# A change to a kernel

A Trainium2 kernel in raw Bass for eight cores. Each change is traced through the code before it is run; then its result is given, and at the end why.

## The inputs

From the reference program:

~~~python
D_MODEL = 1024
BATCH = 2
SEQ = 8192
DEPTH = 2
N_MEM = 256
D_A = D_MODEL // 2
D_B = D_MODEL // 2
A_KERNEL = 31
B_KERNEL = 3
D_EVEN_IN = 2 * D_A + 3 * D_B
CHUNK = 128
C_GROUPS = 8
D_C = D_MODEL
C_GROUP_DIM = D_C // C_GROUPS
XA_HEADS = 4
XA_HEAD_DIM = D_MODEL // XA_HEADS
D_FF = ((8 * D_MODEL // 3 + 255) // 256) * 256
N_EVEN = (DEPTH + 1) // 2
N_ODD = DEPTH // 2
RMS_EPS = 1e-6
LN_EPS = 1e-5
kernel_name = 'hybrid_conv_sgu_memxattn_encoder'
def setup_inputs(seed: int = 0) -> dict:
    key = jax.random.key(seed)
    ks = iter(jax.random.split(key, 40))
    def nrm(shape, scale):
        return jax.random.normal(next(ks), shape, jnp.float32) * scale
    def gain(shape):
        return 1.0 + 0.1 * jax.random.normal(next(ks), shape, jnp.float32)
    D = D_MODEL
    return {
        'x': nrm((BATCH, SEQ, D), 1.0),
        'mem': nrm((BATCH, N_MEM, D), 1.0),
        'g_mix': gain((DEPTH, D)),
        'g_xattn': gain((DEPTH, D)),
        'g_mem': gain((DEPTH, D)),
        'g_ffn': gain((DEPTH, D)),
        'g_final': gain((D,)),
        'ev_w_in': nrm((N_EVEN, D, D_EVEN_IN), D ** -0.5),
        'ev_a_conv_w': nrm((N_EVEN, A_KERNEL, D_A), A_KERNEL ** -0.5),
        'ev_a_conv_b': nrm((N_EVEN, D_A), 0.02),
        'ev_a_ln_g': gain((N_EVEN, D_A)),
        'ev_a_ln_b': nrm((N_EVEN, D_A), 0.02),
        'ev_b_conv_w': nrm((N_EVEN, B_KERNEL, D_B), B_KERNEL ** -0.5),
        'ev_b_conv_b': nrm((N_EVEN, D_B), 0.02),
        'ev_w_out': nrm((N_EVEN, D_A + D_B, D), (D_A + D_B) ** -0.5),
        'od_w_in': nrm((N_ODD, D, 2 * D_C), D ** -0.5),
        'od_c_ln_g': gain((N_ODD, D_C)),
        'od_c_ln_b': nrm((N_ODD, D_C), 0.02),
        'od_w_s': nrm((N_ODD, C_GROUPS, CHUNK, CHUNK), CHUNK ** -0.5),
        'od_b_s': gain((N_ODD, C_GROUPS, CHUNK)),
        'od_w_out': nrm((N_ODD, D_C, D), D_C ** -0.5),
        'xa_w_q': nrm((DEPTH, D, D), D ** -0.5),
        'xa_w_k': nrm((DEPTH, D, D), D ** -0.5),
        'xa_w_v': nrm((DEPTH, D, D), D ** -0.5),
        'xa_w_o': nrm((DEPTH, D, D), D ** -0.5),
        'ffn_w_gate': nrm((DEPTH, D, D_FF), D ** -0.5),
        'ffn_w_up': nrm((DEPTH, D, D_FF), D ** -0.5),
        'ffn_w_down': nrm((DEPTH, D_FF, D), D_FF ** -0.5),
    }
~~~

## The kernel

This version passes the check below. Parts that the changes do not touch are left out, as marked.

~~~python
import numpy as np
import concourse.bass as bass
import concourse.mybir as mybir
from contextlib import ExitStack
from concourse.bass_utils import run_bass_kernel_spmd
F32 = mybir.dt.float32
BF16 = mybir.dt.bfloat16
AF = mybir.ActivationFunctionType
ALU = mybir.AluOpType
NCORES = 8
D = 1024
KC = 8
SEQ = 8192
TCORE = 2048
TH = 1024
NHALF = 2
TT = 512
# ... lines 18 to 23 stand in the diff
NS = 8
WSLOT = 2048
RMS_EPS = 1e-6
# ... lines 27 to 31 left out
NPH = 8
CPB = 128 // NPH
NG = 512 // CPB
ML = TH // NPH
ME = ML + 4
# ... lines 37 to 39 left out
L0, XA0, FF0, L1, XA1, FF1 = range(6)
GCOL = {L0: V_GMIX, XA0: V_GXA, FF0: V_GFFN, L1: V_GMIX + 8, XA1: V_GXA + 8, FF1: V_GFFN + 8}
class Tally:
# ... lines 43 to 45 left out
    def up(self, sem, *key, by=1):
        self.count[sem] = self.count.get(sem, 0) + by
        self.moment[(sem,) + key] = self.count[sem]
        return self.sems[sem], by
    def at(self, sem, *key):
        if self.known is None:
            return self.sems[sem], 1
        return self.sems[sem], self.known[(sem,) + key]
SEMS = """init diag mask vec cab wt mst sgbd ws xh sq sum ln rstd nT nTh memn av ag sig aext bh bc bt bext
# ... lines 55 to 61 stand in the diff
    def __init__(self, nc):
        self.nc = nc
        self.off = SB_BASE
        self.hbm()
        self.sbuf()
        self.ps = [nc.alloc_psum_tensor(f"ps{i}", [128, TT], F32) for i in range(8)]
    def sb(self, name, shape, dtype):
        n = 4 if dtype == F32 else 2
        for s in shape[1:]:
            n *= s
        off = (self.off + 31) // 32 * 32
        t = self.nc.alloc_sbuf_tensor_at(name, list(shape), dtype, offset=off)
        self.off = off + n
        assert self.off <= SB_LIMIT, (name, self.off)
        return t
    def hbm(self):
# ... lines 78 to 84 stand in the diff
        self.convw = din("convw", [128, NG * NSH * NPH])
        self.aD = self.nc.dram_tensor("aD", [2, NPH, 128, 2 * ME], BF16, kind="Internal").ap()
        self.od_w_s = din("od_w_s", [128, 8, 128])
        self.ev_w_in = din("ev_w_in", [D * 2560])
        self.ev_w_out = din("ev_w_out", [D * D])
# ... lines 90 to 96 left out
    def sbuf(self):
        sb = self.sb
        self.hb = [sb(f"hT{i}", [128, KC, TT], F32) for i in range(4)]
        h_end, self.off = self.off, self.off - 2 * KC * TT * 4
        self.wmx = [sb(f"wmx{i}", [128, 4, NSH, 128], BF16) for i in range(4)]
# ... lines 102 to 109 stand in the diff
        wt_off = (self.off + 31) // 32 * 32
        self.wt = sb("wt", [128, NG * NSH * NPH], BF16)
        self.mask = sb("mask", [128, CPB], BF16)
# ... lines 113 to 121 left out
        self.rs = [sb(f"rs{i}", [128, TT], F32) for i in range(2)]
# ... lines 123 to 125 left out
        g_end, self.off = self.off, self.off - 8 * 128 * 4
        self.kT = sb("kT", [128, 4, NMEM], BF16)
        self.vT = sb("vT", [128, 4, NMEM], BF16)
        assert self.off == g_end
        self.small = sb("small", [128, 16], F32)
        self.epsc = sb("epsc", [128, 2], F32)
# ... lines 132 to 137 stand in the diff
        self.aP = sb("aP", [128, 2, 8, 2, ME], BF16)
        a2, self.off = self.off, a1
        self.yB = sb("yB", [128, 4, TH], BF16)
        self.off = a2
        self.b_ext = sb("b_ext", [128, 4, XROWS], BF16)
# ... lines 143 to 145 left out
        self.off = w0 + 2 * 4 * NSH * 128 * 2
        self.yA = sb("yA", [128, 4, NPH, ML], BF16)
        assert self.off <= u_end
        self.off = u0
# ... lines 150 to 152 left out
        l1_end, self.off = self.off, u0
# ... lines 154 to 156 left out
        self.off = u0
        self.hid = sb("hid", [128, FC, TH], BF16)
        self.off = max(self.off, l1_end)
        rsn1 = sb("rsn1", [128, TT], F32)
        self.sqacc = sb("sqacc", [128, TT], F32)
        self.off = max(self.off, u_end)
        self.rsn = [sb("rsn0", [128, TT], F32), rsn1]
        self.sqf = []
        for i, o in enumerate((wt_off, diag_off)):
            self.off = o
            self.sqf.append(sb(f"sqf{i}", [128, TT], F32))
def weight_plan(m):
    plan = []
    def slab(name, w, c0, cw, kc, done):
# ... lines 171 to 182 stand in the diff
    def attention(l):
        for s in range(2):
            slab(("k", l, s), m.xa_w["k"][l], s * 512, 512, KC, ("kp", l, s, 3))
            slab(("v", l, s), m.xa_w["v"][l], s * 512, 512, KC, ("kv", l, s, 3))
# ... lines 187 to 209 left out
    place, held, i = {}, [None] * NS, 0
# ... lines 211 to 215 left out
        before = [x for x in dict.fromkeys(held[s:s + n]) if x is not None]
        place[name] = (s, cw, kc, src, before)
# ... lines 218 to 220 left out
class Program:
# ... lines 222 to 224 left out
        self.up, self.at = self.tally.up, self.tally.at
        self.slabs = weight_plan(m)
        self.place = {}
# ... lines 228 to 233 left out
    def slab(self, *name):
        s, cw, kc = self.slabs[name][:3]
        return self.m.wbuf[:, s * WSLOT:s * WSLOT + kc * cw].rearrange("p (k c) -> p k c", c=cw)
# ... lines 237 to 242 left out
    def load(self, e, *name):
        s, cw, kc, src, before = self.slabs[name]
        for done in before:
            e.wait_ge(*self.at(*done))
        e.dma_start(out=self.m.wbuf[:, s * WSLOT:s * WSLOT + kc * cw], in_=src).then_inc(*self.up(f"w{s}", name, by=16))
    def bank(self, e, name, end, hold=False):
# ... lines 249 to 257 left out
        self.place[name] = b
# ... lines 259 to 261 left out
    def temp(self, e, name, end, of=4):
# ... lines 263 to 286 left out
    def group(self, e, name, end, pairs, n=TT, split=None, ready=None):
        ps = self.bank(e, name, end)
        out = ps[:, 0:n] if split is None else ps[:, 0:n].rearrange("p (a b) -> p a b", a=split)
        for i, (l, r) in enumerate(pairs):
            for moment in ready[i] if ready is not None else ():
                e.wait_ge(*self.at(*moment))
            ins = e.matmul(out, lhsT=l, rhs=r, start=(i == 0), stop=(i == len(pairs) - 1))
        ins.then_inc(*self.up(*name))
# ... lines 295 to 319 left out
    def pe_square_sums(self, e, key, ks, n=TT):
        m = self.m
        for k in ks:
            if k == 0:
                self.bank(e, ("sum",) + key, ("ln",) + key, hold=True)
            q = m.sq[self.pe_sq % 4]
            self.pe_sq += 1
            e.wait_ge(*self.at("sq", *key, k))
            e.matmul(self.psum("sum", *key)[:, 0:n], lhsT=m.ones[:, :], rhs=q[:, 0:n], start=(k == 0),
                     stop=(k == KC - 1)).then_inc(*self.up("sum", *key, k))
            if k == KC - 1:
                self.bank_held.discard(self.place[("sum",) + key])
    def pe_total(self, e, p, h, step):
# ... lines 333 to 335 left out
        if u < 2 and s == 11:
            ps = self.bank(e, ("tot", p, h, u), ("tln", p, h, u), hold=True)
# ... lines 338 to 340 left out
    def pe_l0(self, e, h):
        m, up, at = self.m, self.up, self.at
        first = h == 0
        def project(kind, end, slab, jl, j, tt, fresh=False):
            self.first_use(e, *slab)
# ... lines 346 to 356 stand in the diff
            project("av", "aext", slab, j % 2, j, tt, fresh=(j == 0))
        def a_gate(j, tt):
            slab = ("ga" if j < 2 else "gb", h)
            project("ag", "sig", slab, j % 2, j, tt)
        def conv(u):
            e.wait_ge(*at(f"ar{u}", h))
            for x in range(4):
                q = 4 * u + x
                e.wait_ge(*at("wmd" if q == 7 and not first else "wm", h, q, 3))
                w = self.wm_of(h, q)
                ps = self.bank(e, ("conv", h, q), ("ac", h, q))
                for gl in range(4):
                    for d in range(NSH):
                        ins = e.matmul(ps[:, gl * ML:(gl + 1) * ML],
                                       lhsT=m.aP[:, u, 4 * (x % 2) + gl, x // 2, d:d + ML],
                                       rhs=w[:, gl, d, :], start=(d == 0), stop=(d == NSH - 1))
                ins.then_inc(*up("conv", h, q))
        def back(j, hq):
            ps = self.bank(e, ("back", h, j, hq), ("yA", h, j, hq))
            for i in range(4):
                if j == 0:
                    e.wait_ge(*at("acn", h, 4 * hq + i))
                ins = e.transpose(ps[:, i * ML:(i + 1) * ML], m.ac[:, 4 * hq + i, j * 128:(j + 1) * 128], m.ident[:, :])
            ins.then_inc(*up("back", h, j, hq))
# ... lines 381 to 393 stand in the diff
            self.pe_square_sums(e, ("x", 1), (0,))
            a_gate(3, 0)
            self.pe_square_sums(e, ("x", 1), range(1, 8))
# ... lines 397 to 403 left out
        for j in range(4):
            a_value(j, 1)
            if not first and j == 3:
                self.pe_square_sums(e, ("mem", 0), (6, 7), NMEM)
# ... lines 408 to 421 stand in the diff
                conv(0)
        if first:
            conv(0)
        conv(1)
        e.wait_ge(*at("diag", 3))
# ... lines 427 to 433 stand in the diff
                    back(0, j - 1)
                    back(1, j - 1)
                project("gb", "yB", ("b", h), j, j, tt)
# ... lines 437 to 439 left out
        nxt = (("x", 2), ("x", 3)) if first else (("r", 0), ("r", 1))
        steps = ((0,), (1, 2), (3, 4), (5, 6), (7,))
        for n in range(16):
            tt, mc = divmod(n, 8)
            self.first_use(e, "o", h, mc // 4)
            w, c = self.slab("o", h, mc // 4), slice((mc % 4) * 128, (mc % 4 + 1) * 128)
            pairs = [(w[:, 4 + j, c], self.ph(self.yBq(j), tt)) for j in range(4)]
            pairs += [(w[:, j, c], self.ph(m.yA[:, j, :, :], tt)) for j in range(4)]
            ready = [[("yB", h, j, tt)] for j in range(4)] + [[("yA", h, j, 1)] for j in range(4)]
# ... lines 449 to 459 stand in the diff
        m, up, at = self.m, self.up, self.at
        p = (XA0, XA1)[l]
        step = 0
        def memory(kind, slab, s, total=False):
            nonlocal step
            self.wait_slab(e, slab, l, s)
# ... lines 466 to 472 left out
        def query_keys(s):
            self.wait_slab(e, "q", l, s)
            w = self.slab("q", l, s)
            for c in range(KC):
                ps = self.bank(e, ("qkp", l, s, c), ("qkd" if c % 2 else "qka", l, s, c))
                for j in range(4):
                    if c == 0:
                        e.wait_ge(*at("kvc", l, s, "kp", j))
                    ins = e.matmul(ps[:, (j // 2) * NMEM:(j // 2 + 1) * NMEM], lhsT=w[:, j, c * 128:(c + 1) * 128],
                                   rhs=m.kT[:, j, :], start=(j % 2 == 0), stop=(j % 2 == 1))
                ins.then_inc(*up("qkp", l, s, c))
        def values_out(s):
            self.wait_slab(e, "ao", l, s)
            w = self.slab("ao", l, s)
            for i in range(8):
                hl, mc, dh = i // 4, i // 2 % 2, i % 2
                self.group(e, ("vop", l, s, i), ("vod" if dh else "voa", l, s, i),
                           [(m.vT[:, j, mc * 128:(mc + 1) * 128], w[:, j, dh * 512:(dh + 1) * 512])
                            for j in (2 * hl, 2 * hl + 1)],
                           ready=[[("kvc", l, s, "kv", j)] for j in (2 * hl, 2 * hl + 1)] if i % 4 == 0 else None)
        def scores(hh, tt):
            nonlocal step
            for mc in range(2):
                kk = 2 * hh + mc
                ready = self.normed(p, h, tt) if hh == 0 and mc == 0 else [[] for k in range(KC)]
# ... lines 498 to 500 left out
                self.group(e, ("scr", l, h, hh, tt, mc), ("exp", l, h, hh, tt, mc),
                           [(m.qk[:, k, kk * 128:(kk + 1) * 128], m.nT[:, k, self.tok(tt)]) for k in range(KC)],
                           ready=ready)
# ... lines 504 to 506 left out
        def normalizer(hh, tt):
            self.group(e, ("ssm", l, h, hh, tt), ("sln", l, h, hh, tt),
                       [(m.ones[:, :], m.pT[:, k, self.tok(tt)]) for k in (2 * hh, 2 * hh + 1)],
                       ready=[[("exp", l, h, hh, tt, mc)] for mc in range(2)])
        if h == 0:
            if l == 0:
                e.wait_ge(*at("memn", KC - 1, 1))
# ... lines 514 to 540 left out
        for n in range(16):
            tt, mc = divmod(n, 8)
            ready = [[("pTm", l, h, k // 2, tt, k % 2)] if mc == 0 else [] for k in range(KC)]
# ... lines 544 to 555 left out
    def pe_ff(self, e, l, h):
        m, up, at = self.m, self.up, self.at
        p = (FF0, FF1)[l]
        step = 0
        for s in range(6):
            wg, wu = self.slab("fg", l, h, s), self.slab("fu", l, h, s)
            for tt in range(NTT):
                for fl in range(4 if s < 5 else 2):
                    f, c = 4 * s + fl, slice(fl * 128, (fl + 1) * 128)
                    self.first_use(e, "fg", l, h, s)
                    self.group(e, ("gate", l, h, f, tt), ("silu", l, h, f, tt),
                               [(wg[:, k, c], m.nT[:, k, self.tok(tt)]) for k in range(KC)],
                               ready=self.normed(p, h, tt) if f == 0 else None)
# ... lines 569 to 578 left out
        for n, (s, tt) in enumerate(order):
            self.first_use(e, "fd", l, h, s)
            w = self.slab("fd", l, h, s)
            self.group(e, ("down", l, h, s, tt), ("res", p, h, tt, s),
                       [(w[:, f, :], m.hid[:, f, self.tok(tt)]) for f in range(FC)],
                       ready=[[("hid", l, h, f, tt)] for f in range(FC)] if s == 0 else None)
# ... lines 585 to 604 left out
    def pe_l1(self, e, h):
        m, up, at = self.m, self.up, self.at
        step = 0
        for tt in range(NTT):
            for cc in range(4):
                c = tt * 4 + cc
                for fh in range(2):
                    self.first_use(e, "sv", h, fh)
                    w = self.slab("sv", h, fh)
                    self.group(e, ("lv", h, c, fh), ("gel", h, c, fh),
                               [(m.nT[:, k, c * 128:(c + 1) * 128], w[:, k, :]) for k in range(KC)],
                               ready=self.normed(L1, h, tt) if cc == 0 and fh == 0 else None)
                    self.pe_total(e, L1, h, step)
                    step += 1
        for tt in range(NTT):
            for g in range(8):
                w = self.slab("su", h, g // 4)
                ps = self.bank(e, ("mix", h, tt, g), ("t1", h, tt, g))
                for cc in range(4):
# ... lines 624 to 626 left out
                    ins = e.matmul(ps[:, cc * 128:(cc + 1) * 128], lhsT=m.v_ln[:, c, g * 128:(g + 1) * 128],
                                   rhs=m.w_sT[:, g, :], start=True, stop=True)
                ins.then_inc(*up("mix", h, tt, g))
# ... lines 630 to 634 left out
        for n in range(16):
# ... lines 636 to 638 left out
            self.group(e, ("lproj", h, tt, mc), ("res", L1, h, tt, mc),
                       [(w[:, k, (mc % 4) * 128:(mc % 4 + 1) * 128], m.y[:, k, self.tok(tt)]) for k in range(KC)],
                       ready=[[("y", h, tt, k)] for k in range(KC)] if mc == 0 else None)
# ... lines 642 to 656 left out
    def act_square(self, e, key, k, src, n=TT):
        q = self.sqbuf(e, ("sum", *key, k))
        e.activation(out=q[:, 0:n], in_=src, func=AF.Square).then_inc(*self.up("sq", *key, k))
    def act_rstd(self, e, key, end, n=TT):
        m = self.m
        t = self.temp(e, ("ln",) + key, ("rstd",) + key)
        e.wait_ge(*self.at("sum", *key, KC - 1))
        e.activation(out=t[:, 0:n], in_=self.psum("sum", *key)[:, 0:n], func=AF.Ln, scale=1.0 / D,
                     bias=m.epsc[:, 0:1]).then_inc(*self.up("ln", *key))
        r = self.rsbuf(e, key, end)
        e.wait_ge(*self.at("ln", *key))
        e.activation(out=r[:, 0:n], in_=t[:, 0:n], func=AF.Exp, scale=-0.5).then_inc(*self.up("rstd", *key))
# ... lines 669 to 693 left out
    def act_l0(self, e, h):
        m, up, at = self.m, self.up, self.at
        first = h == 0
# ... lines 697 to 712 stand in the diff
                         func=AF.Sigmoid).then_inc(*up("sig", h, j, tt))
        if first:
            for k in range(KC):
# ... lines 716 to 727 stand in the diff
            gate(3, 0)
            for k in range(3, 8):
                x_square(1, k)
            self.act_rstd(e, ("x", 1), ("nT", L0, 0, 1, KC - 1))
# ... lines 732 to 735 left out
        for j in range(4):
            if not first and j == 2:
                mem_square(0)
                mem_square(1)
            gate(j, 1)
# ... lines 741 to 754 stand in the diff
                             func=AF.Copy).then_inc(*up("bt", h, j, tt))
        e.wait_ge(*at("bna", h, NPH - 1))
        e.activation(out=m.lsm[:, 16:24], in_=m.lsm[:, 0:16].rearrange("p (q two) -> p q two", two=2)[:, :, 1],
# ... lines 758 to 779 left out
        conv_bias(2, 1)
        conv_bias(3, 1)
        if first:
# ... lines 783 to 791 stand in the diff
            for tt in range(NTT):
                for k in range(KC):
                    e.wait_ge(*at("res", L0, 0, tt, k))
                    self.act_square(e, ("r", tt), k, m.hb[tt][:, k, :])
                self.act_rstd(e, ("r", tt), ("nT", XA0, 0, tt, KC - 1))
    def act_xa(self, e, l, h):
        m, up, at = self.m, self.up, self.at
        p = (XA0, XA1)[l]
        step = 0
        def memory(kind, dst, s, stat=False):
            nonlocal step
            for j in range(4):
# ... lines 804 to 806 left out
                if s == 1 and j == 0:
                    e.wait_ge(*(at("qkp", l, 0, KC - 1) if kind == "kp" else at("vop", l, 0, 7)))
                e.wait_ge(*at(kind, l, s, j))
                e.activation(out=dst[:, j, :], in_=self.psum(kind, l, s, j)[:, 0:NMEM],
                             func=AF.Copy).then_inc(*up("kvc", l, s, kind, j))
# ... lines 812 to 874 left out
    def act_ff(self, e, l, h):
        m, up, at = self.m, self.up, self.at
        p = (FF0, FF1)[l]
        step = 0
        for s in range(6):
            for tt in range(NTT):
                for fl in range(4 if s < 5 else 2):
# ... lines 882 to 886 left out
                    e.wait_ge(*at("gate", l, h, f, tt))
                    e.activation(out=t[:, :], in_=self.psum("gate", l, h, f, tt)[:, :],
                                 func=AF.Silu).then_inc(*up("silu", l, h, f, tt))
        if p == FF1 and h == 1:
            for s, tt in self.last_order():
                q = self.sqbuf(e, ("fsum", s, tt))
                e.wait_ge(*at("res", p, h, tt, s))
                e.activation(out=q[:, :], in_=m.hb[2 + tt][:, s, :], func=AF.Square).then_inc(*up("fsq", s, tt))
                if s == KC - 1:
                    t = self.temp(e, ("fln", tt), ("frs", tt))
                    e.wait_ge(*at("fsum", s, tt))
                    e.activation(out=t[:, :], in_=self.psum("fsum", tt)[:, :], func=AF.Ln, scale=1.0 / D,
                                 bias=m.epsc[:, 0:1]).then_inc(*up("fln", tt))
                    e.wait_ge(*at("fln", tt))
                    e.activation(out=m.rs[tt][:, :], in_=t[:, :], func=AF.Exp, scale=-0.5).then_inc(*up("frs", tt))
            for k in range(2):
                e.wait_ge(*at("finp", k))
                e.activation(out=m.hb[3][:, k, :], in_=m.hb[3][:, k, :], func=AF.Identity,
                             scale=m.vec[:, V_GFIN + k:V_GFIN + k + 1]).then_inc(*up("fina", k))
# ... lines 906 to 908 left out
        m, up, at = self.m, self.up, self.at
        step = 0
        for tt in range(NTT):
# ... lines 912 to 927 left out
        for tt in range(NTT):
# ... lines 929 to 935 left out
    def dve(self, e):
        m = self.m
        e.wait_ge(*self.at("init", "ident"))
        e.tensor_reduce(out=m.mask32[:, :], in_=m.ident[:, :].rearrange("p (a b) -> p b a", b=CPB),
                        axis=mybir.AxisListType.X, op=ALU.add).then_inc(*self.up("mask", 0))
# ... lines 941 to 967 left out
    def dve_scale(self, e, p, h, tt, ks):
        m = self.m
        key = ("x", 2 * h + tt) if p == L0 else ("r", tt)
        early = p == L0 or (p, h) == (XA0, 0)
        r = m.rs[self.place[("rs",) + key]] if early else m.rsn[tt]
        for k in ks:
            if k == 0:
                if self.nT_free(p, h, tt) is not None:
                    e.wait_ge(*self.at(*self.nT_free(p, h, tt)))
                e.wait_ge(*(self.at("rstd", *key) if early else self.at("trs", *((p, 0) if h else (p - 1, 1)), tt)))
            g = GCOL[p] + k
# ... lines 979 to 994 stand in the diff
        if phased:
            r, ps = r.rearrange("p (m q) -> p m q", q=NPH), ps.rearrange("p (q m) -> p m q", q=NPH)
        e.wait_ge(*self.at(*name))
        e.tensor_tensor(out=r, in0=r, in1=ps, op=ALU.add).then_inc(*self.up("res", p, h, tt, mc))
# ... lines 999 to 1009 left out
    def dve_l0(self, e, h):
        m, up, at = self.m, self.up, self.at
        first = h == 0
        def gated(j, tt):
# ... lines 1014 to 1032 stand in the diff
            for x in range(4):
                q = 4 * u + x
# ... lines 1035 to 1040 stand in the diff
                    out=m.ac[:, :, q * 64:(q + 1) * 64].rearrange("p q (g c) -> p q g c", c=CPB),
                    in0=self.psum("conv", h, q)[:, :].rearrange("p (g q c) -> p q g c", g=4, c=CPB),
                    in1=m.cab[:, q * 64:(q + 1) * 64].rearrange("p (g c) -> p g c", c=CPB).unsqueeze(1).to_broadcast(
                        [128, NPH, 4, CPB]), op=ALU.add).then_inc(*up("ac", h, q))
# ... lines 1045 to 1051 left out
        def norm(qs):
            for q in qs:
                if q == 0:
                    e.wait_ge(*at("lsm", h, 1))
                e.tensor_scalar(out=m.ac[:, q, :], in0=m.ac[:, q, :], scalar1=m.lsm[:, 2 * q:2 * q + 1],
                                scalar2=m.lsm[:, 24 + q:25 + q], op0=ALU.subtract,
                                op1=ALU.mult).then_inc(*up("acn", h, q))
        def mixed(j, tt):
            e.wait_ge(*at("gb", h, j, tt))
            e.wait_ge(*at("cvt", h, j, tt))
            e.tensor_tensor(out=self.ph(self.yBq(j), tt),
                            in0=self.psum("gb", h, j, tt)[:, :].rearrange("p (m q) -> p q m", q=NPH),
                            in1=self.tbuf("cvt", h, j, tt)[:, :].rearrange("p (m q) -> p q m", q=NPH),
                            op=ALU.mult).then_inc(*up("yB", h, j, tt))
        def memory(ks):
            r = m.rs[self.place["rs", "mem", 0]]
            for k in ks:
                if k == 0:
                    e.wait_ge(*at("rstd", "mem", 0))
                for l in range(2):
                    g = V_GMEM + l * 8 + k
                    e.scalar_tensor_tensor(out=m.memnT[:, l, k, :], in0=m.mst[:, k, :], scalar=m.vec[:, g:g + 1],
                                           in1=r[:, 0:NMEM], op0=ALU.mult, op1=ALU.mult).then_inc(*up("memn", k, l))
        if first:
# ... lines 1076 to 1084 stand in the diff
            gated(0, 0)
            self.dve_scale(e, L0, 1, 1, range(2, 8))
            for j in range(1, 4):
                gated(j, 0)
        for j in range(4):
# ... lines 1090 to 1100 stand in the diff
                conv(0)
                stats(0)
        if first:
# ... lines 1104 to 1108 left out
        for q in range(NPH):
            if q == 0:
                e.wait_ge(*at("bns", h, 1, NPH - 1))
# ... lines 1112 to 1118 left out
        for n in range(16):
            tt, mc = divmod(n, 8)
            self.dve_residual(e, L0, h, tt, mc, "oproj", h, tt, mc, phased=True)
# ... lines 1122 to 1133 stand in the diff
        m, up, at = self.m, self.up, self.at
        p = (XA0, XA1)[l]
        step = 0
        nxt = (p, 1) if h == 0 else (p + 1, 0)
        pairs = [(0, 0), (0, 2), (0, 4), (0, 6), (1, 0), (1, 2), (1, 4), (1, 6)]
# ... lines 1139 to 1166 left out
        def normalizer(hh, tt):
            r = m.rs[self.place["rs", "p", l, h, hh, tt]]
            e.wait_ge(*at("srs", l, h, hh, tt))
            for mc in range(2):
                x = m.pT[:, 2 * hh + mc, self.tok(tt)]
                e.tensor_tensor(out=x, in0=x, in1=r[:, :], op=ALU.mult).then_inc(*up("pTm", l, h, hh, tt, mc))
# ... lines 1173 to 1209 left out
    def dve_ff(self, e, l, h):
        m, up, at = self.m, self.up, self.at
# ... lines 1212 to 1214 left out
        for s in range(6):
            for tt in range(NTT):
                for fl in range(4 if s < 5 else 2):
# ... lines 1218 to 1223 left out
                    e.tensor_tensor(out=m.hid[:, f, self.tok(tt)], in0=self.psum("up", l, h, f, tt)[:, :],
                                    in1=self.tbuf("silu", l, h, f, tt)[:, :],
                                    op=ALU.mult).then_inc(*up("hid", l, h, f, tt))
# ... lines 1227 to 1232 left out
        nxt = (p, 1) if h == 0 else (p + 1, 0)
        order = self.last_order() if final else [(s, tt) for s in range(8) for tt in range(NTT)]
        for n, (s, tt) in enumerate(order):
# ... lines 1236 to 1259 left out
    def dve_l1(self, e, h):
        m, up, at = self.m, self.up, self.at
# ... lines 1262 to 1270 left out
        for tt in range(NTT):
# ... lines 1272 to 1284 left out
        for tt in range(NTT):
# ... lines 1286 to 1300 left out
        nxt = (L1, 1) if h == 0 else (XA1, 0)
# ... lines 1302 to 1306 left out
    def build_block(self, e, h, q, sem):
# ... lines 1308 to 1311 left out
        for gl in range(4):
# ... lines 1313 to 1315 left out
            e.tensor_tensor(out=w[:, gl, :, :].rearrange("p d (q c) -> p (d q) c", c=CPB),
                            in0=m.mask[:, :].unsqueeze(1).to_broadcast([128, NSH * NPH, CPB]),
                            in1=m.wt[:, c0:c0 + NSH * NPH].unsqueeze(2).to_broadcast([128, NSH * NPH, CPB]),
                            op=ALU.mult).then_inc(*self.up(sem, h, q, gl))
    def pool(self, e):
        m, up, at = self.m, self.up, self.at
# ... lines 1322 to 1331 left out
        e.dma_start(out=m.w_sT[:, :, :], in_=m.od_w_s).then_inc(*up("ws", 0, by=16))
# ... lines 1333 to 1339 left out
        e.wait_ge(*at("frs", 1))
        for k in range(2):
            x = m.hb[3][:, k, :]
            e.tensor_tensor(out=x, in0=x, in1=m.rs[1][:, :], op=ALU.mult).then_inc(*up("finp", k))
    def pool_l0(self, e, h):
        m, up, at = self.m, self.up, self.at
        first = h == 0
# ... lines 1347 to 1350 left out
        if first:
            e.wait_ge(*at("x13", 0))
            e.dma_start(out=m.wt[:, :], in_=m.convw).then_inc(*up("wt", 0, by=16))
# ... lines 1354 to 1367 left out
        if first:
# ... lines 1369 to 1371 left out
            for j in range(4):
                e.tensor_tensor(out=m.diagB[:, j, :, :], in0=m.ident[:, :].unsqueeze(1).to_broadcast([128, 3, 128]),
                                in1=m.vec[:, V_CBW + j * 3:V_CBW + (j + 1) * 3].unsqueeze(2).to_broadcast([128, 3, 128]),
                                op=ALU.mult).then_inc(*up("diag", j))
# ... lines 1376 to 1390 left out
        m, up, at = self.m, self.up, self.at
# ... lines 1392 to 1403 left out
    def sp(self, e):
        m, up, at = self.m, self.up, self.at
        def tokens(i):
# ... lines 1407 to 1417 stand in the diff
                e.dma_start(out=m.aP[:, u, :, :, :].rearrange("p g j m -> p (g j m)"),
# ... lines 1419 to 1425 stand in the diff
        e.dma_start(out=m.cab[:, :], in_=m.lnc[1, 0:512].partition_broadcast(128)).then_inc(*up("cab", 0, by=16))
# ... lines 1427 to 1434 stand in the diff
        e.dma_start(out=m.mst[:, :, :].rearrange("p k m -> p (k m)"), in_=m.mem).then_inc(*up("mst", 0, by=16))
        rearranged(1)
        e.wait_ge(*at("vop", 0, 1, 7))
        e.dma_start(out=m.sgb[:, :, :].rearrange("p g q -> p (g q)"),
                    in_=m.lnc[0, :].partition_broadcast(128)).then_inc(*up("sgbd", 0, by=16))
        for i in range(4):
            for k in range(0, KC, 2):
                if i == 3 and k == 0:
                    e.wait_ge(*at("fina", 1))
                else:
                    e.wait_ge(*at("fin", i, k + 1))
                e.dma_start(out=m.out[i, k // 2],
                            in_=m.hb[i][:, k:k + 2, :].rearrange("p k c -> p (k c)")).then_inc(*up(f"o{i}{k // 2}", 0, by=16))
# ... lines 1448 to 1485 left out
def _host_inputs(inp):
    f = lambda a: np.ascontiguousarray(np.asarray(a, np.float32))
    x = f(inp["x"])
    mem = f(inp["mem"])
# ... lines 1490 to 1532 left out
    for c in range(NCORES):
        b, s0 = c // 4, (c % 4) * TCORE
        xin = np.zeros((NHALF, D, XROWS), np.float32)
        for h in range(NHALF):
            t0 = s0 + h * TH
            xin[h, :, :TH] = x[b, t0:t0 + TH].T
            lo = max(t0 - HALO, 0)
            xin[h, :, TH + HALO - (t0 - lo):TH + HALO] = x[b, lo:t0].T
            hi = min(t0 + TH + HALO, SEQ)
            xin[h, :, TH + HALO:TH + HALO + (hi - t0 - TH)] = x[b, t0 + TH:hi].T
# ... lines 1543 to 1550 stand in the diff
def kernel(**inputs):
    nc = _get_program()
    in_maps = _host_inputs(inputs)
# ... lines 1554 to 1560 left out
~~~

## The check

Each version is built for the chip and then run in the instruction-level simulator with its race detector on. The run must end, and the outputs must be finite and agree with the reference within bounds. A version can fail by a data race, a semaphore race, a deadlock, NaN or inf, wrong values, a read of memory that it has not written, or a refusal by the build. The simulator fills memory that was never written with NaN and refuses most reads of bytes that still belong to an earlier tile. The race detector takes semaphore waits and drains, with what follows from them, as order. Queue order serves between TensorE's matmuls and transposes, except in the row-tile case below; on another engine it does not order a compute instruction's write after an earlier compute instruction's read, whatever the distance. It also counts as data races, when nothing orders them, two engines on one PSUM bank and 32-partition quadrant, reads included; two matmuls from different row tiles of one tiling mode into one bank and quadrant; and two Pool instructions in which different Q7 cores both read or both write the same 16 partitions, the cores being counted from each operand's start partition. A wait on an engine's compute instruction covers its earlier compute instructions. Most reads of SBUF or PSUM bytes last written under another tensor's name are refused, padding included.

## Change 1, to the kernel above

~~~diff
--- before.py
+++ after.py
@@ -18,6 +18,7 @@
 NTT = TH // TT
 HALO = 16
 XROWS = TH + 2 * HALO
+NHX = 3 * HALO
 DFF = 2816
 FC = DFF // 128
 NMEM = 256
@@ -55,7 +56,7 @@
  conv ac bna lsm acn back yA cv gb cvt yB oproj res wm wmd
  kp kv kvc qkp qka qkd vop voa vod scr exp ssm sln srs pTm xproj stq add addp bns tot tln trs
  gate up silu hid down wsm sgb lv gel bnv lsr vln mix u ug t1 y lproj
- fsq fsum fln frs fin fina finp aw0 aw1 ar0 ar1""".split()
+ edge fsq fsum fln frs fin fina finp aw0 aw1 ar0 ar1""".split()
 SEMS += [f"w{i}" for i in range(NS)] + [f"x{i}{k}" for i in range(4) for k in range(4)]
 SEMS += [f"o{k}{i}" for i in range(4) for k in range(4)]
 class Mem:
@@ -78,7 +79,7 @@
         def din(name, shape):
             return self.nc.dram_tensor(name, list(shape), F32, kind="ExternalInput").ap()
         self.x_in = din("x_in", [NHALF * NTT, KC // 2, 128, 2 * TT])
-        self.xh_in = din("xh_in", [NHALF, 128, KC * 2 * HALO])
+        self.xh_in = din("xh_in", [128, KC * NHX])
         self.mem = din("mem", [128, KC * NMEM])
         self.vecs = din("vecs", [128, NV])
         self.lnc = din("lnc", [2, D])
@@ -102,8 +103,9 @@
         assert self.off <= h_end
         self.off = h_end
         self.nT = sb("nT", [128, KC, TH], BF16)
-        self.hTh = sb("hTh", [128, KC, 2 * HALO], F32)
-        self.nTh = sb("nTh", [128, KC, 2 * HALO], BF16)
+        self.nTh = sb("nTh", [128, KC, NHX], BF16)
+        self.aE = sb("aE", [128, 2, NPH, 2, 4], BF16)
+        self.bE = sb("bE", [128, 4, 2], BF16)
         self.ident = sb("ident", [128, 128], F32)
         self.ones = sb("ones", [128, 128], BF16)
         self.vec = sb("vec", [128, NV], F32)
@@ -132,6 +134,8 @@
         u0 = self.off
         self.ac = sb("ac", [128, NPH, 512], F32)
         self.off -= NPH * 512 * 4
+        self.hTh = sb("hTh", [128, KC, NHX], F32)
+        self.off = u0
         self.mst = sb("mst", [128, KC, NMEM], F32)
         self.a_ext = sb("a_ext", [128, 2, NPH, 2, ME], BF16)
         a1 = self.off
@@ -171,12 +175,13 @@
         rows = kc * 128
         plan.append((name, cw, kc, w[c0 * rows:(c0 + cw) * rows].rearrange("(p x) -> p x", p=128), done))
     for h in range(NHALF):
-        slab(("va", h), m.ev_w_in, 0, 256, KC, ("av", h, 1, -1))
-        slab(("ga", h), m.ev_w_in, 512, 256, KC, ("ag", h, 1, -1))
-        slab(("vb", h), m.ev_w_in, 256, 256, KC, ("av", h, 3, -1))
-        slab(("gb", h), m.ev_w_in, 768, 256, KC, ("ag", h, 3, -1))
-        slab(("h", h), m.ev_w_in, 1024, 512, KC, ("bh", h, 3, -1))
-        slab(("c", h), m.ev_w_in, 2048, 512, KC, ("bc", h, 3, -1))
+        last = 1 if h else -1
+        slab(("va", h), m.ev_w_in, 0, 256, KC, ("av", h, 1, last))
+        slab(("ga", h), m.ev_w_in, 512, 256, KC, ("ag", h, 1, last))
+        slab(("vb", h), m.ev_w_in, 256, 256, KC, ("av", h, 3, last))
+        slab(("gb", h), m.ev_w_in, 768, 256, KC, ("ag", h, 3, last))
+        slab(("h", h), m.ev_w_in, 1024, 512, KC, ("bh", h, 3, last))
+        slab(("c", h), m.ev_w_in, 2048, 512, KC, ("bc", h, 3, last))
         slab(("b", h), m.ev_w_in, 1536, 512, KC, ("gb", h, 3, 1))
         for i in range(2):
             slab(("o", h, i), m.ev_w_out, i * 512, 512, KC, ("oproj", h, 1, 4 * i + 3))
@@ -346,11 +351,11 @@
             w = self.slab(*slab)
             if tt < 0:
                 pairs = [(w[:, k, jl * 128:(jl + 1) * 128], m.nTh[:, k, :]) for k in range(KC)]
-                ready = [[("nTh", h, k)] for k in range(KC)]
+                ready = [[("nTh", k)] for k in range(KC)]
             else:
                 pairs = [(w[:, k, jl * 128:(jl + 1) * 128], m.nT[:, k, self.tok(tt)]) for k in range(KC)]
                 ready = self.normed(L0, h, tt)
-            self.group(e, (kind, h, j, tt), (end, h, j, tt), pairs, 2 * HALO if tt < 0 else TT,
+            self.group(e, (kind, h, j, tt), (end, h, j, tt), pairs, NHX if tt < 0 else TT,
                        ready=ready if fresh else None)
         def a_value(j, tt):
             slab = ("va" if j < 2 else "vb", h)
@@ -381,13 +386,13 @@
         if first:
             self.pe_square_sums(e, ("x", 0), range(8))
             a_value(0, 0)
-            self.pe_square_sums(e, ("halo", 0), (0, 1), 2 * HALO)
+            self.pe_square_sums(e, ("halo",), (0, 1), NHX)
             a_gate(0, 0)
-            self.pe_square_sums(e, ("halo", 0), (2, 3), 2 * HALO)
+            self.pe_square_sums(e, ("halo",), (2, 3), NHX)
             a_value(1, 0)
-            self.pe_square_sums(e, ("halo", 0), (4, 5), 2 * HALO)
+            self.pe_square_sums(e, ("halo",), (4, 5), NHX)
             a_gate(1, 0)
-            self.pe_square_sums(e, ("halo", 0), (6, 7), 2 * HALO)
+            self.pe_square_sums(e, ("halo",), (6, 7), NHX)
             a_value(2, 0)
             a_gate(2, 0)
             a_value(3, 0)
@@ -408,14 +413,13 @@
             a_gate(j, 1)
             if not first and j == 2:
                 self.pe_square_sums(e, ("mem", 0), (0, 1), NMEM)
-            a_value(j, -1)
-            if not first and j == 2:
-                self.pe_square_sums(e, ("mem", 0), (2, 3), NMEM)
-            a_gate(j, -1)
-            if not first and j == 2:
-                self.pe_square_sums(e, ("mem", 0), (4, 5), NMEM)
+            if first:
+                a_value(j, -1)
+                a_gate(j, -1)
+            elif j == 2:
+                self.pe_square_sums(e, ("mem", 0), range(2, 6), NMEM)
         for j in range(4):
-            for tt in (0, 1, -1):
+            for tt in (0, 1, -1) if first else (0, 1):
                 project("bh", "bt", ("h", h), j, j, tt)
                 project("bc", "bext", ("c", h), j, j, tt)
             if j == 1 and not first:
@@ -427,7 +431,9 @@
         for tt in range(NTT):
             for j in range(4):
                 if tt == 0:
-                    e.wait_ge(*at("bext", h, j, -1))
+                    e.wait_ge(*at("bext", h, j, -1 if first else 1))
+                    if not first:
+                        e.wait_ge(*at("edge", 2))
                 self.group(e, ("cv", h, j, tt), ("cvt", h, j, tt),
                            [(m.diagB[:, j, k, :], m.b_ext[:, j, tt * TT + k:tt * TT + k + TT]) for k in range(3)])
                 if tt == 1 and j in (1, 2):
@@ -449,11 +455,8 @@
             self.group(e, ("oproj", h, tt, mc), ("res", L0, h, tt, mc), pairs, split=NPH, ready=None if mc else ready)
             if n < 4:
                 self.pe_square_sums(e, nxt[0], (2 * n, 2 * n + 1))
-            if 7 <= n <= 11:
-                if first:
-                    self.pe_square_sums(e, ("halo", 1), steps[n - 7], 2 * HALO)
-                else:
-                    self.pe_square_sums(e, nxt[1], steps[n - 7])
+            if 7 <= n <= 11 and not first:
+                self.pe_square_sums(e, nxt[1], steps[n - 7])
             if n >= 13 and first:
                 self.pe_square_sums(e, nxt[1], (2 * (n - 13), 2 * (n - 13) + 1))
     def pe_xa(self, e, l, h):
@@ -697,16 +700,16 @@
         def x_square(i, k):
             e.wait_ge(*at(f"x{i}{k // 2}", 0))
             self.act_square(e, ("x", i), k, m.hb[i][:, k, :])
-        def halo_square(hh, k):
+        def halo_square(k):
             if k == 0:
-                e.wait_ge(*at("xh", hh))
-            self.act_square(e, ("halo", hh), k, m.hTh[:, k, :], 2 * HALO)
+                e.wait_ge(*at("xh", 0))
+            self.act_square(e, ("halo",), k, m.hTh[:, k, :], NHX)
         def mem_square(k):
             if k == 0:
                 e.wait_ge(*at("mst", 0))
             self.act_square(e, ("mem", 0), k, m.mst[:, k, :], NMEM)
         def gate(j, tt):
-            n = 2 * HALO if tt < 0 else TT
+            n = NHX if tt < 0 else TT
             t = self.temp(e, ("sig", h, j, tt), ("aext", h, j, tt))
             e.wait_ge(*at("ag", h, j, tt))
             e.activation(out=t[:, 0:n], in_=self.psum("ag", h, j, tt)[:, 0:n],
@@ -716,12 +719,12 @@
                 x_square(0, k)
             self.act_rstd(e, ("x", 0), ("nT", L0, 0, 0, KC - 1))
             for k in range(4):
-                halo_square(0, k)
+                halo_square(k)
             gate(0, 0)
             for k in range(4, 8):
-                halo_square(0, k)
+                halo_square(k)
             gate(1, 0)
-            self.act_rstd(e, ("halo", 0), ("nTh", 0, KC - 1), 2 * HALO)
+            self.act_rstd(e, ("halo",), ("nTh", KC - 1), NHX)
             gate(2, 0)
             for k in range(3):
                 x_square(1, k)
@@ -741,14 +744,15 @@
             if not first and j == 2:
                 for k in range(2, 6):
                     mem_square(k)
-            gate(j, -1)
+            if first:
+                gate(j, -1)
             if not first and j == 2:
                 mem_square(6)
                 mem_square(7)
                 self.act_rstd(e, ("mem", 0), ("memn", KC - 1, 1), NMEM)
         for j in range(4):
-            for tt in (0, 1, -1):
-                n = 2 * HALO if tt < 0 else TT
+            for tt in (0, 1, -1) if first else (0, 1):
+                n = NHX if tt < 0 else TT
                 t = self.temp(e, ("bt", h, j, tt), ("bext", h, j, tt))
                 e.wait_ge(*at("bh", h, j, tt))
                 e.activation(out=t[:, 0:n], in_=self.psum("bh", h, j, tt)[:, 0:n],
@@ -783,9 +787,6 @@
             for k in range(KC):
                 x_square(2, k)
             self.act_rstd(e, ("x", 2), ("nT", L0, 1, 0, KC - 1))
-            for k in range(KC):
-                halo_square(1, k)
-            self.act_rstd(e, ("halo", 1), ("nTh", 1, KC - 1), 2 * HALO)
             for k in range(KC):
                 x_square(3, k)
         else:
@@ -979,16 +980,14 @@
             e.scalar_tensor_tensor(out=m.nT[:, k, self.tok(tt)], in0=m.hb[2 * h + tt][:, k, :],
                                    scalar=m.vec[:, g:g + 1], in1=r[:, :], op0=ALU.mult,
                                    op1=ALU.mult).then_inc(*self.up("nT", p, h, tt, k))
-    def dve_halo(self, e, h, ks):
+    def dve_halo(self, e, ks):
         m = self.m
-        r = m.rs[self.place["rs", "halo", h]]
+        r = m.rs[self.place["rs", "halo"]]
         for k in ks:
             if k == 0:
-                e.wait_ge(*self.at("rstd", "halo", h))
-                if h:
-                    e.wait_ge(*self.at("bc", 0, 3, -1))
+                e.wait_ge(*self.at("rstd", "halo"))
             e.scalar_tensor_tensor(out=m.nTh[:, k, :], in0=m.hTh[:, k, :], scalar=m.vec[:, V_GMIX + k:V_GMIX + k + 1],
-                                   in1=r[:, 0:2 * HALO], op0=ALU.mult, op1=ALU.mult).then_inc(*self.up("nTh", h, k))
+                                   in1=r[:, 0:NHX], op0=ALU.mult, op1=ALU.mult).then_inc(*self.up("nTh", k))
     def dve_residual(self, e, p, h, tt, mc, *name, phased=False):
         m = self.m
         r, ps = m.hb[2 * h + tt][:, mc, :], self.psum(*name)[:, :]
@@ -1014,19 +1013,32 @@
             ps, t = self.psum("av", h, j, tt), self.tbuf("sig", h, j, tt)
             e.wait_ge(*at("av", h, j, tt))
             e.wait_ge(*at("sig", h, j, tt))
-            pieces = [(2 + tt * (TT // NPH), TT // NPH, 0)] if tt >= 0 else [(0, 2, 0), (ME - 2, 2, HALO)]
-            for m0, w, i0 in pieces:
-                ins = e.tensor_tensor(out=m.a_ext[:, j // 2, :, j % 2, m0:m0 + w],
+            body, edge = m.a_ext[:, j // 2, :, j % 2, :], m.aE[:, j // 2, :, j % 2, :]
+            if tt >= 0:
+                pieces = [(body, 2 + tt * (TT // NPH), TT // NPH, 0)]
+                if first and tt == 1:
+                    pieces.append((edge, 0, 2, TT - HALO))
+            else:
+                pieces = [(body, 0, 2, 0), (body, ME - 2, 2, HALO), (edge, 2, 2, 2 * HALO)]
+            for to, m0, w, i0 in pieces:
+                ins = e.tensor_tensor(out=to[:, :, m0:m0 + w],
                                       in0=ps[:, i0:i0 + w * NPH].rearrange("p (m q) -> p q m", q=NPH),
                                       in1=t[:, i0:i0 + w * NPH].rearrange("p (m q) -> p q m", q=NPH), op=ALU.mult)
             ins.then_inc(*up("aext", h, j, tt))
         def short(j):
-            for tt in (0, 1, -1):
+            for tt in (0, 1, -1) if first else (0, 1):
                 ps, t = self.psum("bc", h, j, tt), self.tbuf("bt", h, j, tt)
                 e.wait_ge(*at("bc", h, j, tt))
                 e.wait_ge(*at("bt", h, j, tt))
-                for o0, i0, w in [(1 + tt * TT, 0, TT)] if tt >= 0 else [(0, HALO - 1, 1), (1 + TH, HALO, 1)]:
-                    ins = e.tensor_tensor(out=m.b_ext[:, j, o0:o0 + w], in0=ps[:, i0:i0 + w], in1=t[:, i0:i0 + w],
+                body, edge = m.b_ext[:, j, :], m.bE[:, j, :]
+                if tt >= 0:
+                    pieces = [(body, 1 + tt * TT, 0, TT)]
+                    if first and tt == 1:
+                        pieces.append((edge, 0, TT - 1, 1))
+                else:
+                    pieces = [(body, 0, HALO - 1, 1), (body, 1 + TH, HALO, 1), (edge, 1, 2 * HALO, 1)]
+                for to, o0, i0, w in pieces:
+                    ins = e.tensor_tensor(out=to[:, o0:o0 + w], in0=ps[:, i0:i0 + w], in1=t[:, i0:i0 + w],
                                           op=ALU.mult)
                 ins.then_inc(*up("bext", h, j, tt))
         def conv(u):
@@ -1035,6 +1047,8 @@
                 e.wait_ge(*at("conv", h, q))
                 if q == 0:
                     e.wait_ge(*at("cab", 0))
+                    if not first:
+                        e.wait_ge(*at("memn", KC - 1, 1))
                     e.wait_ge(*at("aw0", h))
                     e.wait_ge(*at("aw1", h))
                 e.tensor_tensor(
@@ -1076,9 +1090,9 @@
             self.dve_scale(e, L0, 0, 0, range(8))
             gated(0, 0)
             gated(1, 0)
-            self.dve_halo(e, 0, range(6))
+            self.dve_halo(e, range(6))
             gated(2, 0)
-            self.dve_halo(e, 0, (6, 7))
+            self.dve_halo(e, (6, 7))
             gated(3, 0)
             self.dve_scale(e, L0, 0, 1, range(8))
         else:
@@ -1090,11 +1104,22 @@
             gated(j, 1)
             if not first and j == 3:
                 memory(range(1, 5))
-            gated(j, -1)
+            if first:
+                gated(j, -1)
+            elif j % 2:
+                u = j // 2
+                e.wait_ge(*at("aw%d" % u, 0))
+                e.wait_ge(*at("aext", 0, 3, -1))
+                e.tensor_copy(out=m.a_ext[:, u, :, :, 0:2], in_=m.aE[:, u, :, :, 0:2])
+                e.tensor_copy(out=m.a_ext[:, u, :, :, ME - 2:ME], in_=m.aE[:, u, :, :, 2:4]).then_inc(*up("edge", u))
             if not first and j == 2:
                 memory((0,))
             if not first and j == 3:
                 memory(range(5, 8))
+        if not first:
+            e.wait_ge(*at("bext", 0, 3, -1))
+            e.tensor_copy(out=m.b_ext[:, :, 0:1], in_=m.bE[:, :, 0:1])
+            e.tensor_copy(out=m.b_ext[:, :, 1 + TH:2 + TH], in_=m.bE[:, :, 1:2]).then_inc(*up("edge", 2))
         for j in range(4):
             short(j)
             if j == 1 and not first:
@@ -1122,12 +1147,8 @@
             nxt = (L0, 1) if first else (XA0, 0)
             if n in (3, 4, 5):
                 self.dve_scale(e, *nxt, 0, {3: (0, 1), 4: (2, 3, 4, 5), 5: (6, 7)}[n])
-            if n in (10, 11):
-                ks = range(4) if n == 10 else range(4, 8)
-                if first:
-                    self.dve_halo(e, 1, ks)
-                else:
-                    self.dve_scale(e, XA0, 0, 1, ks)
+            if n in (10, 11) and not first:
+                self.dve_scale(e, XA0, 0, 1, range(4) if n == 10 else range(4, 8))
         if first:
             self.dve_scale(e, L0, 1, 1, (0, 1))
     def dve_xa(self, e, l, h):
@@ -1407,11 +1428,9 @@
             for k in range(0, KC, 2):
                 e.dma_start(out=m.hb[i][:, k:k + 2, :].rearrange("p k c -> p (k c)"),
                             in_=m.x_in[i, k // 2]).then_inc(*up(f"x{i}{k // 2}", 0, by=16))
-        def halo(h):
-            e.dma_start(out=m.hTh[:, :, :].rearrange("p k c -> p (k c)"), in_=m.xh_in[h]).then_inc(*up("xh", h, by=16))
         def rearranged(h):
             for u in range(2):
-                e.wait_ge(*at("aext", h, 2 * u + 1, -1))
+                e.wait_ge(*(at("edge", u) if h else at("aext", h, 2 * u + 1, -1)))
                 e.dma_start(out=m.aD[u].rearrange("p c x -> c p x"),
                             in_=m.a_ext[:, u, :, :, :].rearrange("p q j m -> p q (j m)")).then_inc(*up(f"aw{u}", h, by=16))
                 e.wait_ge(*at(f"aw{u}", h))
@@ -1419,7 +1438,7 @@
                             in_=m.aD[u].rearrange("p (c g) x -> (p c) (g x)", g=8)).then_inc(*up(f"ar{u}", h, by=16))
         e.dma_start(out=m.vec[:, :], in_=m.vecs).then_inc(*up("vec", 0, by=16))
         tokens(0)
-        halo(0)
+        e.dma_start(out=m.hTh[:, :, :].rearrange("p k c -> p (k c)"), in_=m.xh_in).then_inc(*up("xh", 0, by=16))
         self.wait_slab(e, "vb", 0)
         self.wait_slab(e, "gb", 0)
         tokens(1)
@@ -1427,8 +1446,6 @@
         rearranged(0)
         e.wait_ge(*at("conv", 0, 7))
         tokens(2)
-        e.wait_ge(*at("nTh", 0, KC - 1))
-        halo(1)
         e.wait_ge(*at("yB", 0, 3, 0))
         tokens(3)
         e.wait_ge(*at("back", 0, 3, 1))
@@ -1543,8 +1560,8 @@
         m = dict(shared)
         xt = xin[:, :, :TH].reshape(NHALF, KC // 2, 2, 128, NTT, TT).transpose(0, 4, 1, 3, 2, 5)
         m["x_in"] = np.ascontiguousarray(xt).reshape(NHALF * NTT, KC // 2, 128, 2 * TT)
-        xh = xin[:, :, TH:].reshape(NHALF, KC, 128, 2 * HALO).transpose(0, 2, 1, 3)
-        m["xh_in"] = np.ascontiguousarray(xh).reshape(NHALF, 128, KC * 2 * HALO)
+        xh = np.concatenate([xin[0, :, TH:], xin[1, :, TH + HALO:]], axis=1).reshape(KC, 128, NHX)
+        m["xh_in"] = np.ascontiguousarray(xh.transpose(1, 0, 2)).reshape(128, KC * NHX)
         m["mem"] = np.ascontiguousarray(mem[b].T.reshape(KC, 128, NMEM).transpose(1, 0, 2)).reshape(128, KC * NMEM)
         in_maps.append(m)
     return in_maps
~~~

### Trace

1. Hunks in order.
 - `NHX` = 48; semaphore `edge`; `xh_in` becomes [128, 384].
 - `hTh` moves from its own space to the start `u0` of the union, beside `ac` and `mst`; `nTh` widens to 48 columns; `aE`, `bE` are new.
 - Weight slabs: the h = 1 release keys go from tt = -1 to tt = 1.
 - PE: halo projections and halo sums only in half 0, n = 48; half-1 `cv` waits on `edge`; the ("halo", 1) sums go.
 - ACT: halo squares, gates and `bt` only in half 0.
 - DVE: `dve_halo` runs once; `gated` and `short` also write `aE`, `bE`; half 1 copies them to `a_ext`, `b_ext`; `conv` gains a `memn` wait.
 - SP: second halo load and its `nTh` wait go; `rearranged(1)` waits on `edge`. Host: one 48-column halo per core.

2. Host columns. `xin[0, :, TH:]` gives 32 columns: left halo of half 0 at 0..15, its right halo at 16..31. `xin[1, :, TH + HALO:]` gives the right halo of half 1 at 32..47. The missing left halo of half 1 is the last 16 tokens of half 0, columns 496..511 of tt = 1. The reshape to (KC, 128, 48) and the transpose give [128, 384], the shape that the flattened `hTh` takes.

3. Do the edge pieces pick those columns? In `gated`, for h = 0 and tt = 1, `(edge, 0, 2, TT - HALO)` reads 496 to 512 as two m by eight q, into `aE` 0:2. For tt = -1: columns 0..15 to body m 0..1, 16..31 to m 130..131 (ME = 132), 32..47 to `aE` 2:4. In `short`, `bE` 0 comes from column 511, and `bE` 1 from column 32, the first token after half 1. Body 0 takes column 15 and body 1025 column 16. All are the wanted neighbours. The reads stay inside 48 because the projections and the ACT outputs use n = NHX.

4. Space. The old pair took 1024 + 512 bytes; now `nTh` takes 768, `aE` 256 and `bE` 16, padded to 32. Fixed use falls. In the union `ac` is 16384 bytes, `hTh` 1536, `mst` 8192, and `a_ext` starts after `mst` with 8448 bytes. So `hTh` overlaps only `ac` and `mst` among the printed neighbours. `ac` began at a rounded offset, and `self.off -= NPH * 512 * 4` returns to it; restoring `u0` makes `mst` round to the same place.

5. Can `ac` overwrite `hTh` while it is read? DVE reads in `dve_halo`, increments `nTh` per k; PE waits for all eight in `a_value(0, -1)` through `ready = [[("nTh", k)] ...]`. PE later increments `conv`, and DVE waits `conv` 0, 0 before the first `ac` write. The ACT reads give `sq`, which PE waits for in `pe_square_sums` before the same `conv`. Both readers are ordered by semaphores, not by DVE queue order. The `mst` load waits for `back` 0, 3, 1, later still. Closed.

6. Is half 1's `ac` safe over `mst`? `memory` reads `mst` on DVE up to k = 7, l = 1. Without the second halo, would anything order those reads before DVE's own write? The added `e.wait_ge(*at("memn", KC - 1, 1))` at q = 0 does, and it covers the earlier reads. ACT's reads go through `sq` to PE sums and then to `conv`. The increment awaited is issued at j = 3, before any half-1 `conv` on DVE, so the wait cannot block itself.

7. The `a_ext` copies. RAW on one engine: `aE` is written by DVE, and the Trainium skill's VectorE page warns that DRAIN does not make a same-engine read after write safe. The copy waits on `aext` 0, 3, -1, the last `gated` of half 0, so every `aE` piece is covered. WAR: the half-0 DMA out of `a_ext` is awaited as `aw` u. PE reads of half 0's `ac`, which shares bytes with `a_ext`, precede `oproj`, which DVE awaited in the residuals.
 Copy shapes are [128, 8, 2, 2] on both sides, bf16 in SBUF with three free dims: legal.

8. Does SP read a whole `a_ext[:, u]`? At j = 1, u = 0: `gated` (0,0), (1,0), (0,1), (1,1) wrote m 2..129 for both j; the two copies write 0..1 and 130..131; the second increments `edge` to 1. At j = 3 it becomes 2. A wait covers the earlier DVE instructions, so all 132 columns are landed under the name `a_ext`. `edge` has one incrementing engine, so no other increment can satisfy the wait. `aw1` of half 1 depends only on edge 1 and SP, so DVE's later wait for it before `ac` ends.

9. `b_ext` in half 1. DVE waits `bext` 0, 3, -1, then copies columns 0 and 1025, increments `edge` to 3. Half-0 `cv` reads precede the awaited `oproj`. PE waits `bext` 1, j, 1, the last `short` piece, and `edge` 2. `cv` reads columns 0..1025: tt = 1, k = 2 ends at 1026 exclusive. All are written.

10. Slab releases. Half 1 uses va and ga last at j = 1, tt = 1, vb and gb at j = 3, tt = 1, and h and c at j = 3, tt = 1. `last = 1` names those; half 0 keeps -1, last in (0, 1, -1). No printed `at` still names a dropped increment.

11. Deadlock in the reordered memory sums. ACT: squares 0, 1, `gate(2, 1)`, squares 2..7 over four `sq` buffers. PE: sums 0, 1 after `a_gate(2, 1)`, then 2..5, `a_value(3, 1)`, sums 6, 7. Square 4 needs sum 0, square 6 sum 2, square 7 sum 3; all are issued before PE needs square 6. DVE stops in `memory((0,))` for `rstd`, but `gated(2, 1)` is already done, so the banks and temps of the earlier gates are released. Closed.

12. End of half 0. ACT squares x2 then x3; PE sums x2 at n = 0..3 and x3 at n = 13..15, the same order, so the `sq` ring agrees. Square 4 of x3 waits for sum 0 at n = 13; ACT has no other printed half-0 work then. With `rs` taken in turn the slots shift: x3 follows x1, mem follows x2, r0 follows x3, r1 follows mem. Each predecessor's scaling can finish first. `rsbuf`'s body is left out.

13. Removed SP wait. `nTh` 0, 7 stood before `halo(1)`, which is gone. `tokens(2)` is behind `conv` 0, 7 and `tokens(3)` behind `yB` 0, 3, 0, both of which are later than `nTh`. `nTh` is never rewritten, so the removed `bc` wait protects nothing. Pool's waits in `pool_l0`, `nT_free` and `first_use` are left out; the printed lines give no dead key there.

14. Weighing. No fault stands. The riskiest new access is `hTh` inside the bytes of `ac` and `mst`; it is closed by PE's `nTh` waits ahead of `conv`, and half 1's `ac` over `mst` by the `memn` wait. The second is the `aE` copy, closed by the wait on `aext` 0, 3, -1. The remaining doubt is in left-out lines. The forecast is a pass.

Verdict before the run: it passes the check (chance of passing: 85 in 100).

### Result

The version passed the check. It also gave the right result on a Trainium2 chip.

## Why change 1 passed

A near version failed with a data race:

~~~text
RaceCondition: Single-core race (core 0)
WRITE(ac_83) without proper synchronization with prior op READ(mst_85) which is DVE instruction #180, but this WRITE is only synchronized with DVE instructions through #176.
Prior Instruction I-12805 : DVE TensorScalarPtr out=[dt.bfloat16@memnT_77_set+3584:[[4096, 128], [1, 256]]] in=[dt.float32@mst_85_set+1536:[[2048, 128], [1, 256]], dt.float32@vec_57_set+46:[[112, 128], [1, 1]], dt.float32@rs1_72_set:[[512, 128], [1, 256]]] op0=AluOpType.mult reverse0=False op1=AluOpType.mult reverse1=False apply_transpose=False is_tensor_scalar_addr=False is_scalar_tensor_tensor=True is_tensor_tensor_scan=False negate_second_output=False  update:S[memn]++1
[cut]
~~~

From that version to this one:

~~~diff
--- before.py
+++ after.py
@@ -1048,4 +1048,6 @@
                 if q == 0:
                     e.wait_ge(*at("cab", 0))
+                    if not first:
+                        e.wait_ge(*at("memn", KC - 1, 1))
                     e.wait_ge(*at("aw0", h))
                     e.wait_ge(*at("aw1", h))
~~~

The riskiest place is half 1's `ac`. It starts at `u0`, as `mst` does, and DVE's `memory` reads `mst` before DVE's `conv` writes `ac`. The rule comes from the check, and the message applies it: queue order on DVE does not order a write after an earlier read. The new line `e.wait_ge(*at("memn", KC - 1, 1))` makes the order explicit; it names the last read, so it covers all of them.

The near version lacks only that wait. The message names the read of `mst` at element 1536 giving `memnT` at 3584, which is k = 6, l = 1. The first `ac` write covers columns 0..63 of each 512-float phase, so of k = 5..7 it touches only k = 6. The write was synchronised through #176, and #180 is four instructions later. The second `edge` copy is followed at once by `memory(range(5, 8))`, so (6, 1) is its fourth successor; #176 is therefore likely that copy, reached through `aw1`.

In the earlier kernel `aw1` also hung on a DVE instruction before those reads. What covered them there was likely PE's bank wait on a later `bext` ahead of `conv`; `bank` is left out. Whether the near version would harm a chip is not run.

The trace in hindsight. Step 6 decided it: it asked whether anything else ordered `memory`'s reads of `mst` before the half-1 `ac` write and closed that on the added `memn` wait, the line whose absence raced. Two remarks are too strong, and neither changes the verdict. Step 4 says that `hTh` overlaps only `ac` and `mst` among the printed neighbours, but `hid` is also placed at `u0` in the printed code; DVE writes `hid` only after it has awaited `oproj`, which PE issues after its `nTh` waits. Step 12 puts the x3 sums at n = 13..15, but the printed line gives only k = 0..5 there; the sums of k = 6 and 7 are not in the printed lines. The byte counts recount: `ac` 16384, `mst` 8192, `hTh` 1536, `a_ext` 8448. Step 12's "mem follows x2" puts mem in slot 1, which agrees with `rs1` in the message; it rested on the left-out `rsbuf`. Step 13's remark on `pool_l0`, `nT_free` and `first_use` also rested on left-out lines. The pass settles both doubts for the simulator, and the run on the chip gave the right result.

To carry over. When a change drops projections or DVE work between a buffer's last reads and a same-engine write to another tensor in the same bytes, check that a semaphore wait that covers the last read, by naming it or a later instruction of that engine, still stands before that write.
